# A change to a kernel

A Trainium2 kernel in raw Bass. Each change is traced through the code before it is run; then its result is given, and at the end why.

## The inputs

From the reference program:

~~~python
D_MODEL = 1024
BATCH = 1
SEQ = 256
DEPTH = 1
MLA_HEADS = 8
QK_NOPE_DIM = 64
QK_ROPE_DIM = 32
QK_HEAD_DIM = QK_NOPE_DIM + QK_ROPE_DIM
V_HEAD_DIM = 64
Q_LORA_RANK = 256
KV_LORA_RANK = 128
ROPE_THETA = 10000.0
Q_BLOCK = 128
MLA_OUT = MLA_HEADS * V_HEAD_DIM
MLA_IN = Q_LORA_RANK + KV_LORA_RANK + QK_ROPE_DIM
RWKV_HEADS = 8
RWKV_HEAD_DIM = 64
RWKV_DIM = RWKV_HEADS * RWKV_HEAD_DIM
DECAY_LORA = 64
ICLR_LORA = 64
VRES_LORA = 32
GATE_LORA = 128
RWKV_GN_EPS = 64e-5
RWKV_IN = 3 * RWKV_DIM + DECAY_LORA + ICLR_LORA + GATE_LORA
N_IN = MLA_IN + RWKV_IN
MIX_DIM = MLA_OUT + RWKV_DIM
N_EXPERTS = 32
TOP_K = 4
D_FF_EXPERT = D_MODEL
SWIGLU_LIMIT = 7.0
SWIGLU_ALPHA = 1.702
EXPERT_BLOCK = 128
DEEPNORM_ALPHA = (2 * DEPTH) ** 0.25
DEEPNORM_BETA = (8 * DEPTH) ** -0.25
LN_EPS = 1e-5
RMS_EPS = 1e-6
DEPTH_2 = 2
D_MIX = D_MODEL
HEAD_DIM = 64
FOX_WIDTH = D_MIX // 4
DIL_WIDTH = D_MIX // 4
HGRN_WIDTH = D_MIX // 2
FOX_HEADS = FOX_WIDTH // HEAD_DIM
HGRN_EXPAND = 128
def setup_inputs(seed=0):
    out = dict(first_inputs(seed))
    for name, value in second_inputs(seed + 1).items():
        if name != "x":
            out[name + "_2"] = value
    return out
def setup_inputs(seed=0):
    import zlib
    import numpy as np
    out = dict(_drawn_inputs(seed))
    spreads = {}
    factors = {'q_norm_g': 3.226,
     'kv_norm_g': 3.079,
     'mla_out_g': 2.913,
     'rwkv_w2': 4.918,
     'rwkv_a2': 3.145,
     'rwkv_k_k': 5.948,
     'rwkv_k_a': 5.257,
     'rwkv_gn_g': 4.098,
     'rwkv_gn_b': 4.517,
     'router_b': 3.451,
     'exp_b1': 7.83,
     'exp_b2': 5.177,
     'ffn1_norm_2': 4.718,
     'mix_norm_2': 4.033,
     'hgrn_lower_bounds_2': 32.443,
     'hgrn_out_norm_2': 24.764,
     'ffn2_norm_2': 5.658,
     'final_norm_2': 8.212}
    for name, (base, spread) in spreads.items():
        noise = np.random.default_rng([zlib.crc32(name.encode()), seed]).standard_normal(out[name].shape)
        drawn = base * np.exp(spread * noise) if base else spread * noise
        out[name] = jnp.asarray(drawn.astype(out[name].dtype))
    for name, factor in factors.items():
        out[name] = (out[name] * factor).astype(out[name].dtype)
    return out
~~~

## The kernel

This version passes the check below. Parts that the changes do not touch are left out, as marked.

~~~python
from contextlib import ExitStack
import numpy as np
import concourse.bass as bass
from concourse import mybir
ALU = mybir.AluOpType
ACT = mybir.ActivationFunctionType
F32 = mybir.dt.float32
F32R = mybir.dt.float32r
I32 = mybir.dt.int32
U8 = mybir.dt.uint8
AX_X = mybir.AxisListType.X
P = 128
T = 256
TT = T // P
D = 1024
DC = D // P
# ... lines 17 to 19 left out
QK = NOPE + ROPE
# ... lines 21 to 27 left out
E = 32
# ... lines 29 to 32 left out
LAYERS = 2
# ... lines 34 to 61 left out
NEG = -1.0e30
def shape_constants():
    i = np.arange(P)
    f = np.float32
    base, rwkv = {}, {}
    base["ident"] = np.eye(P)
    base["ones"] = np.ones((P, P))
    base["heads64"] = (i[:, None] // 64 == i[None] // 64)
    r = np.zeros((P, P))
# ... lines 71 to 74 left out
    base["rot_dil"] = r
    r = np.zeros((P, ROPE))
    for d in range(0, ROPE, 2):
        r[NOPE + d + 1, d] = -1
        r[NOPE + d, d + 1] = 1
    base["rot_mla"] = r
# ... lines 81 to 95 stand in the diff
    base["rev"] = np.tile(E - np.arange(E), (P, 1))
    inv = (np.float32(10000.0) ** (-np.arange(0, ROPE, 2, dtype=f) / f(ROPE))).astype(f)
    col = np.zeros((P, 1))
    col[NOPE:NOPE + ROPE, 0] = np.repeat(inv, 2)
    base["freq_mla"] = col
    inv = (np.float32(500000.0) ** (-np.arange(0, 16, 2, dtype=f) / f(16))).astype(f)
    col = np.zeros((P, 1))
# ... lines 103 to 105 left out
    base["freq_dil"] = col
    base["half_of"] = (i[:, None] // 32 % 2 == i[None] // 64)
    base["expert_of"] = (i[:, None] % 32 == np.arange(E)[None])
    same = i[:, None] // CH == i[None] // CH
# ... lines 110 to 123 left out
    at, where = 0, {}
    for name, a in parts.items():
        where[name] = (at, a.shape[1])
# ... lines 127 to 129 left out
BASE_AT, BASE_N = columns(BASE_PARTS)
RWKV_AT, RWKV_N = columns(RWKV_PARTS)
NLEV = 8
ROWS_A = [("emb_ln_g", 8), ("emb_ln_b", 8), ("ada_b", 48), ("q_norm_g", 2), ("kv_norm_g", 1), ("mla_out_g", 4),
          ("rwkv_mu", 14), ("rwkv_w0", 4), ("rwkv_a0", 4), ("rwkv_k_k", 4), ("rwkv_k_a", 4), ("rwkv_r_k", 4),
          ("rwkv_gn_g", 4), ("rwkv_gn_b", 4), ("ln1_g", 8)]
ROWS_B = [("ln1_b", 8), ("c", 8), ("ln2_g", 8), ("ln2_b", 8), ("ffn1_norm_2", 16), ("mix_norm_2", 16),
          ("hgrn_lower_bounds_2", 8), ("hgrn_out_norm_2", 8), ("ffn2_norm_2", 16), ("final_norm_2", 8)]
def row_places(rows, base):
    at, out = base, {}
# ... lines 140 to 147 left out
class Steps:
    def __init__(self, engine, sem, own):
        self.engine, self.sem, self.own, self.count = engine, sem, own, {}
    def tell(self, ins, name):
        self.count[name] = self.count.get(name, 0) + 1
        ins.then_inc(self.sem(name), 1)
    def step(self, ins, name=None):
        name = name or self.own
        self.tell(ins, name)
        self.engine.wait_ge(self.sem(name), self.count[name])
# ... lines 158 to 166 left out
    def sem(self, name):
        return self.pool[self.names.setdefault(name, len(self.names))]
# ... lines 169 to 175 left out
def build(nc, A, out, stop=None):
    with ExitStack() as ctx:
        names = {}
        def sb(name, shape, dt=F32, where=ctx):
            names[name] = names.get(name, 0) + 1
            if names[name] > 1:
                name = f"{name}_{names[name]}"
            return where.enter_context(nc.sbuf_tensor(name, shape, dt))
        xT = sb("xT", [P, DC, T])
        hT = sb("hT", [P, DC, T])
        base = sb("base", [P, BASE_N])
# ... lines 187 to 190 left out
        bank = [ctx.enter_context(nc.psum_tensor(f"bank{i}", [P, 512], F32)) for i in range(8)]
# ... lines 192 to 199 left out
        def const(name):
            at, n = BASE_AT[name]
            return base[:, at:at + n]
        ident, ones, heads64 = const("ident"), const("ones"), const("heads64")
# ... lines 204 to 207 left out
        def load_unit(sp, kind, n, src, c=None):
# ... lines 209 to 251 left out
        small = ctx.enter_context(nc.semaphore("small_weights_loaded"))
# ... lines 253 to 255 left out
        with ExitStack() as c1, Stage(nc, pool) as S:
            x_in = ps[:, 0:2 * D // T, :].rearrange("p (a c) t -> p a (c t)", a=TT)
            rows = sb("param_rows", [P, 2, P], where=c1)
# ... lines 259 to 264 left out
            h_parts = [sb(f"h_{part}", [P, DC, T], F32R, where=c1) for part in ("high", "low")]
            w_parts = [sb(f"w_{part}", [P, 3, DC, P], F32R, where=c1) for part in ("high", "low")]
# ... lines 267 to 282 left out
            def tile_low(dve, n):
                dve.wait_ge(sem("high_ready"), n + 1)
                nc.vector.tensor_tensor(w_parts[1][:, n % 3, :, :], tile_weights(n), w_parts[0][:, n % 3, :, :].bitcast(F32),
                                        ALU.subtract).then_inc(sem("low_ready"), 1)
            @S.block.sync
            def _(sp):
                sp.dma_start(rows[:, :, :], A["param_rows"].rearrange("(a p) d -> p a d", p=P)).then_inc(sem("rows_loaded"), 16)
                sp.dma_start(base[:, 0:FIRST], A["const_base"][:, 0:FIRST]).then_inc(sem("base_loaded"), 16)
                for a in range(TT):
                    sp.dma_start(x_in[:, a, :], A["x"][0][P * a:P * a + P, :]).then_inc(sem(f"x_loaded{a}"), 16)
                for n in range(ADA_THIRD):
                    load_ada(sp, 0, n)
                for n in range(IN_UNITS):
                    at = 0 if n == 0 else 416 + 256 * (n - 1)
                    load_unit(sp, "in", n, cols8(A["w_in"][0], at), DC)
                    if n == 0:
                        sp.dma_start(base[:, FIRST:BASE_N], A["const_base"][:, FIRST:BASE_N]).then_inc(small, 16)
# ... lines 300 to 302 left out
            def _(act):
                st = Steps(act, sem, "act_step")
                act.dma_start(w_kv[:, :, :], cols8(A["w_in"][0], QLORA, KVLORA + NOPE)).then_inc(sem("kv_loaded"), 16)
                act.dma_start(w_uq[:, :, :], A["w_uq"][0].rearrange("(c p) n -> p c n", p=P)).then_inc(small, 16)
                act.dma_start(w_uk[:, :], A["w_uk"][0]).then_inc(small, 16)
                act.dma_start(w_uv[:, :], A["w_uv"][0]).then_inc(small, 16)
                act.dma_start(posi[NOPE:QK, :], A["positions"].to_broadcast([ROPE, T])).then_inc(small, 16)
# ... lines 310 to 339 left out
            def _(dve):
# ... lines 341 to 365 left out
                dst, bias = mod_third(0)
# ... lines 367 to 386 left out
            def _(pe):
                pe.wait_ge(sem("base_loaded"), 16)
                pe.wait_ge(sem("rows_loaded"), 16)
                nc.tensor.transpose(bank[1][:, 0:N_B], rows[0:N_B, 1, :], ident[0:N_B, 0:N_B]).then_inc(sem("params_turned"), 1)
                nc.tensor.transpose(bank[0][:, 0:N_A], rows[0:N_A, 0, :], ident[0:N_A, 0:N_A]).then_inc(sem("params_turned"), 1)
# ... lines 392 to 420 left out
        KEYS = (P, T)
        AT_KEYS = (0, P)
        def attention(n, scale):
            def tensor(pe, S, lhs, rhs, v):
                sem = S.sem
                def scores(h):
                    if h >= 2:
                        pe.wait_ge(sem("masked"), h - 1)
# ... lines 429 to 431 left out
                def turn(h):
                    pe.wait_ge(sem("probs_scaled"), h + 1)
# ... lines 434 to 437 left out
                    ins.then_inc(sem("probs_turned"), 1)
# ... lines 439 to 453 left out
            def vector(dve, st, S, mask, dst):
# ... lines 455 to 460 left out
                    st.step(nc.vector.tensor_tensor(S.masked[:, b, :], bank[b][:, 0:3 * P], mask, ALU.add), "masked")
# ... lines 462 to 465 left out
                def divide(h):
# ... lines 467 to 469 left out
                    for a in range(TT):
                        part = S.probs[:, b, AT_KEYS[a]:AT_KEYS[a] + KEYS[a]]
                        ins = nc.vector.tensor_scalar(part, part, S.den[:, b, a:a + 1], None, ALU.mult)
                    st.tell(ins, "probs_scaled")
                def take(pair):
                    dve.wait_ge(sem("out_ready"), 2 * pair + 2)
# ... lines 476 to 485 left out
            def scalar(act, st, S):
                sem = S.sem
                def exps(h):
                    b = h % 2
                    act.wait_ge(sem("peak_ready"), h + 1)
                    if h >= 2:
                        act.wait_ge(sem("probs_turned"), h - 1)
# ... lines 493 to 498 left out
                for h in range(n):
                    act.wait_ge(sem("probs_turned"), h + 1)
# ... lines 501 to 507 left out
            S.masked = sb("masked", [P, 2, 3 * P], where=where)
            S.probs = sb("probs", [P, 2, 3 * P], where=where)
            S.turned = sb("turned", [P, 2, 3 * P], where=where)
            S.peak = sb("peak", [P, 2, TT], where=where)
            S.shift = sb("shift", [P, 2, TT], where=where)
            S.den = sb("den", [P, 2, TT], where=where)
# ... lines 514 to 522 left out
        with ExitStack() as c3, Stage(nc, pool) as S:
            sem = S.sem
            sq = sb("sq", [P, 4, T], where=c3)
            root = sb("root", [P, 2, T], where=c3)
# ... lines 527 to 530 left out
            posf = sb("posf", [QK, T], where=c3)
# ... lines 532 to 537 left out
            def _(sp):
                sp.dma_start(lora[0:64, :], A["rwkv_w2"][0]).then_inc(recurrence_in, 16)
                sp.dma_start(lora[64:128, :], A["rwkv_a2"][0]).then_inc(recurrence_in, 16)
                sp.dma_start(g2[:, :], A["rwkv_g2"][0]).then_inc(recurrence_in, 16)
                for n in range(ADA_THIRD):
                    load_ada(sp, 2, n)
                for n in range(8):
                    k = (n + 4) % 8
                    sp.wait_ge(used, UNIT[("ada2", n)] + 1)
                    sp.dma_start(ring[:, k, :], A["exp_w1"][0, 0, P * k:P * k + P, :]).then_inc(loaded[k], 16)
            @S.block.tensor
            def _(pe):
# ... lines 550 to 555 left out
                pe.wait_ge(sem("squares"), 2)
                for c in range(2):
                    nc.tensor.matmul(bank[6][:, 0:T], ones, sq[:, c, :], start=(c == 0), stop=(c == 1))
                nc.tensor.matmul(bank[7][:, 0:T], ones, sq[:, 2, :], start=True, stop=True).then_inc(sem("sums"), 1)
# ... lines 560 to 603 left out
                ins.then_inc(sem("sums"), 1)
# ... lines 605 to 609 left out
                act.wait_ge(sem("sums"), 1)
# ... lines 611 to 630 left out
                act.wait_ge(sem("sums"), 2)
                st.tell(nc.scalar.activation(root[:, 0, :], bank[6][:, 0:T], ACT.Sqrt, bias=1e-6, scale=1.0 / 512), "roots")
            @S.block.vector
            def _(dve):
# ... lines 635 to 659 left out
                dst, bias = mod_third(1)
# ... lines 661 to 672 left out
                dst, bias = mod_third(2)
# ... lines 674 to 698 left out
        with ExitStack() as c4, Stage(nc, pool) as S:
# ... lines 700 to 720 left out
                pe.wait_ge(sem("squares"), 1)
# ... lines 722 to 745 left out
            def _(act):
# ... lines 747 to 749 left out
                for m in range(HP):
                    act.wait_ge(sem("decay_ready"), m // 2 * 2 + 2)
                    ins = nc.scalar.activation(sig[:, T * m:T * m + T], bank[m // 2][:, T * (m % 2):T * (m % 2) + T], ACT.Sigmoid,
                                               bias=par("rwkv_w0", m))
                st.tell(ins, "acts_done")
                for m in range(HP):
                    act.wait_ge(sem("iclr_ready"), m // 2 * 2 + 2)
                    ins = nc.scalar.activation(iclr[:, T * m:T * m + T], bank[2 + m // 2][:, T * (m % 2):T * (m % 2) + T], ACT.Sigmoid,
                                               bias=par("rwkv_a0", m))
# ... lines 759 to 815 left out
        for half in range(2):
            with ExitStack() as c5, Stage(nc, pool) as S:
                sem = S.sem
                mats = [x.rearrange("p (s t) -> p s t", t=P) for x in ring_scratch]
                lt, a3, a2, a4, low, inv_t, inv, low_b = mats
# ... lines 821 to 848 left out
                def _(pe):
                    def token(a):
                        return slice(P * a, P * a + P)
                    for src, b0 in ((beta, 0), (kappa, 4)):
                        for h2 in range(2):
                            for hp in range(2):
                                for a in range(TT):
                                    rows = slice(64 * h2, 64 * h2 + 64)
# ... lines 857 to 859 left out
                    for h2 in range(2):
                        pe.wait_ge(sem("products_taken"), 2 * h2 + 1)
                        for hp in range(2):
                            for a in range(TT):
                                rows = slice(64 * h2, 64 * h2 + 64)
# ... lines 865 to 912 left out
                    for ph in range(2):
                        rows = slice(64 * ph, 64 * ph + 64)
# ... lines 915 to 919 left out
                    for ph in range(2):
                        rows = slice(64 * ph, 64 * ph + 64)
# ... lines 922 to 964 left out
                def _(act):
# ... lines 966 to 980 left out
                    for ph in range(2):
                        act.wait_ge(sem("m_ready"), ph + 1)
                        for h2 in range(2):
                            rows = slice(64 * h2, 64 * h2 + 64)
# ... lines 985 to 988 left out
                    for c in range(1, NCH):
                        act.wait_ge(sem("state_ready"), c)
                        for h2 in range(2):
                            rows = slice(64 * h2, 64 * h2 + 64)
# ... lines 993 to 997 left out
                def _(dve):
# ... lines 999 to 1016 left out
                    for q in range(2):
                        part = slice(4 * q, 4 * q + 4)
# ... lines 1019 to 1023 left out
                    for n, b in enumerate(LEVELS):
                        for q in range(2):
                            dve.wait_ge(sem("growth"), 2 * n + q + 1)
                            part = slice(4 * q, 4 * q + 4)
# ... lines 1028 to 1058 left out
        with ExitStack() as c6, Stage(nc, pool) as S:
# ... lines 1060 to 1067 left out
            def _(pe):
                for j in range(2):
                    nc.tensor.matmul(bank[j][:, :], heads64, flat(o[:, 2 * j:2 * j + 2, :]), start=True, stop=True).then_inc(sem("means"), 1)
                for j in range(2):
                    pe.wait_ge(sem("squares"), j + 1)
                    nc.tensor.matmul(bank[2 + j][:, :], heads64, flat(sq[:, 2 * j:2 * j + 2, :]), start=True, stop=True).then_inc(sem("vars"), 1)
            @S.block.scalar
            def _(act):
                for j in range(2):
                    act.wait_ge(sem("centered"), j + 1)
                    nc.scalar.activation(flat(sq[:, 2 * j:2 * j + 2, :]), flat(o[:, 2 * j:2 * j + 2, :]), ACT.Square).then_inc(sem("squares"), 1)
                for j in range(2):
                    act.wait_ge(sem("vars"), j + 1)
                    nc.scalar.activation(flat(sq[:, 2 * j:2 * j + 2, :]), bank[2 + j][:, :], ACT.Sqrt, bias=64e-5, scale=1.0 / 64).then_inc(sem("roots"), 1)
# ... lines 1082 to 1101 left out
        def layer_norm(S, x, g, b, root, sq, banks, after=None):
            sem = S.sem
            mean, var = bank[banks[0]][:, 0:T], bank[banks[1]][:, 0:T]
            def tensor(pe):
# ... lines 1106 to 1109 left out
                for c in range(DC):
                    if c % 4 == 0:
                        pe.wait_ge(sem("squares"), c // 4 + 1)
                    ins = nc.tensor.matmul(var, ones, sq[:, c, :], start=(c == 0), stop=(c == DC - 1))
                ins.then_inc(sem("var_ready"), 1)
            def scalar(act):
                for j in range(2):
                    act.wait_ge(sem("centered"), j + 1)
                    nc.scalar.activation(sq[:, 4 * j:4 * j + 4, :], x[:, 4 * j:4 * j + 4, :], ACT.Square).then_inc(sem("squares"), 1)
                act.wait_ge(sem("var_ready"), 1)
                nc.scalar.activation(root, var, ACT.Sqrt, bias=1e-5, scale=1.0 / D).then_inc(sem("root_ready"), 1)
                for c in range(DC):
                    act.wait_ge(sem("scaled"), c + 1)
                    nc.scalar.activation(x[:, c, :], x[:, c, :], ACT.Identity, bias=par(b, c)).then_inc(sem("normed"), 1)
# ... lines 1124 to 1140 left out
        with ExitStack() as c7, Stage(nc, pool) as S:
            sem = S.sem
            sq = sb("sq", [P, DC, T], where=c7)
            root = sb("root", [P, T], where=c7)
# ... lines 1145 to 1163 left out
            def _(pe):
# ... lines 1165 to 1194 left out
                nc.tensor.matmul(bank[5][:, 0:E], const("before"), chosen[:, 0, :], start=True, stop=True)
                nc.tensor.matmul(bank[5][:, E:2 * E], const("before"), chosen[:, 1, :], start=True, stop=False)
                nc.tensor.matmul(bank[5][:, E:2 * E], ones, chosen[:, 0, :], start=False, stop=True)
                nc.tensor.matmul(bank[5][:, 2 * E:3 * E], ones, chosen[:, 0, :], start=True, stop=False)
                nc.tensor.matmul(bank[5][:, 2 * E:3 * E], ones, chosen[:, 1, :], start=False, stop=True).then_inc(sem("ranks_ready"), 1)
# ... lines 1200 to 1212 left out
            def _(act):
                act.dma_start(w_r[:, :, :], A["router_w"][0].rearrange("(c p) e -> p c e", p=P)).then_inc(sem("router_loaded"), 16)
                act.dma_start(b_r[:, :], A["router_b"].to_broadcast([P, E])).then_inc(sem("router_loaded"), 16)
                act.dma_start(b2[:, :], A["exp_b2"][0]).then_inc(sem("router_loaded"), 16)
                for part in range(2):
                    for half in range(2):
                        at = 2 * E * part + E * half
                        act.dma_start(b1[at:at + E, :], A["exp_b1"][0, :, F_E * half:F_E * half + F_E]).then_inc(sem("b1_loaded"), 16)
# ... lines 1221 to 1227 left out
                nc.scalar.activation(work[:, :, :], work[:, :, :], ACT.Exp).then_inc(sem("exp_ready"), 1)
# ... lines 1229 to 1287 left out
        with ExitStack() as c8:
# ... lines 1289 to 1298 left out
            with nc.Fori(0, n_passes) as p, Stage(nc, pool) as S:
# ... lines 1300 to 1454 left out
                def _(dve):
# ... lines 1456 to 1514 left out
                    nc.vector.tensor_scalar(flat(rank[:, :, :]), flat(rank[:, :, :]), float(SLOTS), None, ALU.subtract)
        if stop == "experts":
            return
# ... lines 1518 to 1523 stand in the diff
        prods = sb("prods", [P, 4 * T])
# ... lines 1525 to 1531 stand in the diff
        U_FFN2 = U_OUT + WOUT_UNITS
        U_ALL = LAYERS * LAYER_UNITS
# ... lines 1534 to 1572 left out
        def split_low(dve, u, r=0):
            dve.wait_ge(high2, r * LOOP2 + (u + 1))
            nc.vector.tensor_tensor(w_bufs[1][u % BUFS], ring2[:, u % RING2, :], w_bufs[0][u % BUFS].bitcast(F32), ALU.subtract).then_inc(low2, 1)
        with ExitStack() as c9, Stage(nc, pool) as S:
            sem = S.sem
            sq = sb("sq", [P, DC, T], where=c9)
            root = sb("root", [P, T], where=c9)
            ln_pe, ln_act, ln_dve = layer_norm(S, xT, "ln2_g", "ln2_b", root[:, :], sq, (0, 1))
            @S.block.sync
            def _(sp):
# ... lines 1583 to 1590 stand in the diff
            @S.block.scalar
            def _(act):
# ... lines 1593 to 1595 left out
                ln_act(act)
                split_high(act, 1)
# ... lines 1598 to 1603 stand in the diff
                                                           ALU.mult, ALU.add), "x_ready")
                dve.wait_ge(sem("x_ready"), DC)
# ... lines 1606 to 1610 left out
        h_parts = [sb(f"h_{part}", [P, DC, T], F32R) for part in ("high", "low")]
        u_parts = [sb(f"u_{part}", [P, 2, 512], F32R) for part in ("high", "low")]
        silu = sb("silu", [P, 2, 512])
        root = sb("root", [P, T])
        r_tok = sb("r_tok", [P, TT])
        qk = sb("qk", [P, 8, T])
        vv = sb("vv", [P, 2, TT, T])
        qp = sb("qp", [P, 4, T])
        kr = sb("kr", [P, 4, T])
# ... lines 1620 to 1634 stand in the diff
        squares = hT
        tmp = silu[:, :, :].rearrange("p g (a t) -> p (g a) t", a=2)
# ... lines 1637 to 1643 stand in the diff
        pair = lambda ap: ap.rearrange("p (a t) -> p a t", a=2)
        def mix_part(part, c):
            return mix_parts[part][c // 4][:, c % 4, :]
        def phase(S, f, gain, first, flip):
            sem = S.sem
            total = bank[4 ^ flip][:, 0:T]
            def parts_high(act):
                for j in range(4):
# ... lines 1652 to 1655 left out
                    nc.scalar.activation(squares[:, 2 * j:2 * j + 2, :], xT[:, 2 * j:2 * j + 2, :], ACT.Square).then_inc(sem(f + "squares"), 1)
            def part_low(dve, c):
                dve.wait_ge(sem(f + "h_high"), c + 1)
                nc.vector.scalar_tensor_tensor(h_parts[1][:, c, :], xT[:, c, :], par(*gain(c)), h_parts[0][:, c, :].bitcast(F32),
                                               ALU.mult, ALU.subtract).then_inc(sem(f + "h_low"), 1)
            def parts_low(dve, update):
# ... lines 1662 to 1665 left out
                        part_low(dve, 2 * j - 2)
                        part_low(dve, 2 * j - 1)
# ... lines 1668 to 1678 stand in the diff
            def turn_root(dve):
                dve.wait_ge(sem(f + "root"), 1)
                nc.vector.reciprocal(root[:, :], root[:, :]).then_inc(sem(f + "rstd"), 1)
                dve.wait_ge(sem(f + "rstd"), 1)
            def first_unit(pe, u, multiply):
                for c in range(DC):
# ... lines 1685 to 1689 left out
                        pe.wait_ge(low2, u + 1)
                    multiply(1, c)
# ... lines 1692 to 1701 stand in the diff
            kind = [ffn_unit(n) for n in range(FFN_UNITS)]
            unit = {k: n for n, k in enumerate(kind)}
# ... lines 1704 to 1793 left out
            def _(dve):
# ... lines 1795 to 1798 left out
                def scale_silu(r, g):
                    dve.wait_ge(sem(f + "silu"), r * BODY + (g + 1))
                    nc.vector.tensor_tensor(pair(silu[:, g % 2, :]), pair(silu[:, g % 2, :]), two_roots, ALU.mult).then_inc(sem(f + "silu_scaled"), 1)
                def make_units(r, g):
# ... lines 1803 to 1806 left out
                    u, high, low = silu[:, g % 2, :], u_parts[0][:, g % 2, :], u_parts[1][:, g % 2, :]
                    nc.vector.tensor_tensor(u, u, bank_of("up", g)[:, :], ALU.mult).then_inc(sem(f + "u_made"), 1)
                    dve.wait_ge(sem(f + "u_made"), r * BODY + (g + 1))
                    nc.vector.tensor_copy(high, u).then_inc(sem(f + "u_high"), 1)
                    dve.wait_ge(sem(f + "u_high"), r * BODY + (g + 1))
                    nc.vector.tensor_tensor(low, u, high.bitcast(F32), ALU.subtract).then_inc(sem(f + "u_ready"), 1)
                def during(r, n):
# ... lines 1814 to 1822 left out
                    if n == 2:
                        turn_root(dve)
                        scale_gate(r, 0)
                        scale_silu(r, 0)
                        make_units(r, 0)
# ... lines 1828 to 1833 stand in the diff
                    for n in range(LOOP_AT, LOOP_AT + LOOP2):
# ... lines 1835 to 1845 left out
        TILE_OF = {"fq": 0, "fk": 2, "dq": 4, "dk": 6}
        UNIT_BANK = (0, 1, 2, 3, 2, 3, 2, 3, 2, 3, 3, 3, 2, 3)
# ... lines 1848 to 1858 stand in the diff
            out_unit = base_unit + MIX_UNITS
# ... lines 1860 to 1865 left out
            def _(gps):
                gps.wait_ge(sem(f + "total"), 1)
                nc.gpsimd.memset(at_[:, :, :, :], 0.0).then_inc(sem(f + "cleared"), 1)
            @S.block.tensor
            def _(pe):
                def multiply(n):
# ... lines 1872 to 1885 left out
                    if n == 0:
                        ins = first_unit(pe, u, one)
# ... lines 1888 to 1897 left out
                def forget(pe):
# ... lines 1899 to 1905 stand in the diff
                    nc.tensor.matmul(bk[2][:, :], const("rot_dil"), flat(qk[:, 4 + 2 * j:6 + 2 * j, :]), start=True, stop=True
                                     ).then_inc(sem(f + "partners"), 1)
                def scores(h):
                    if h == 0:
                        taken(pe, 4)
                        taken(pe, 5)
                        pe.wait_ge(sem(f + "fox_ready"), 1)
                    if h == 4:
                        pe.wait_ge(sem(f + "rotated"), 2)
                    if h >= 2:
                        pe.wait_ge(sem(f + "masked"), h - 1)
# ... lines 1917 to 1934 stand in the diff
                        taken(pe, 6)
# ... lines 1936 to 1939 left out
                    o = bk[5][64 * (h % 2):64 * (h % 2) + 64, :]
# ... lines 1941 to 1976 left out
                def hgrn_sums(j):
                    pe.wait_ge(sem(f + "o_taken"), j + 1)
                    nc.tensor.matmul(bk[7 - j][:, :], ones, flat(o_sq[:, 2 * j:2 * j + 2, :]), start=True, stop=True).then_inc(sem(f + "o_sums"), 1)
# ... lines 1980 to 2036 left out
                pe.wait_ge(sem(f + "masked"), 7)
# ... lines 2038 to 2046 left out
                pe.wait_ge(sem(f + "masked"), 8)
                out_part(3, tuple(range(DC)))
            @S.block.scalar
            def _(act):
# ... lines 2051 to 2072 left out
                def exps(h):
                    b = h % 2
                    act.wait_ge(sem(f + "peak"), h + 1)
# ... lines 2076 to 2082 stand in the diff
                    if h >= 2:
                        act.wait_ge(sem(f + "values"), h - 1)
                    st.tell(nc.scalar.activation(turned[:, h % 2, :], bk[4][:, 0:3 * P], ACT.Copy), f + "turned_taken")
                def mix_high(p):
                    act.wait_ge(sem(f + "values"), 2 * p + 2)
                    st.tell(nc.scalar.activation(mix_part(0, p), bk[5][:, 0:T], ACT.Copy), f + "mix_high")
                def take_hgrn(j):
                    act.wait_ge(sem(f + "o_ready"), j + 1)
                    nc.scalar.activation(flat(o_sq[:, 2 * j:2 * j + 2, :]), bk[7 - j][:, :], ACT.Square)
                    nc.scalar.activation(flat(o_hgrn[:, 2 * j:2 * j + 2, :]), bk[7 - j][:, :], ACT.Copy).then_inc(sem(f + "o_taken"), 1)
                def hgrn_roots(j):
                    act.wait_ge(sem(f + "o_sums"), j + 1)
                    nc.scalar.activation(flat(o_sq[:, 2 * j:2 * j + 2, :]), bk[7 - j][:, :], ACT.Sqrt, bias=1e-6, scale=1.0 / P).then_inc(sem(f + "o_roots"), 1)
# ... lines 2096 to 2137 left out
            def _(dve):
# ... lines 2139 to 2143 left out
                def take(n):
# ... lines 2145 to 2148 left out
                    dst = {"hf": fgt, "hq": qp, "hg": hg}.get(name, qk)
                    t0 = TILE_OF.get(name, 2 * j)
                    st.tell(nc.vector.tensor_tensor(dst[:, t0:t0 + 2, :], pair(bk[UNIT_BANK[n]][:, :]), two_roots, ALU.mult), f + "dve_took")
                def bounds(j):
                    dve.wait_ge(sem(f + "f_acted"), j + 1)
                    for h in (2 * j, 2 * j + 1):
                        nc.vector.tensor_scalar(fgt[:, h, :], fgt[:, h, :], one_less[:, h:h + 1], floor[:, h:h + 1], ALU.mult, ALU.add)
                        ins = nc.vector.tensor_scalar(kr[:, h, :], kr[:, h, :], one_less[:, h:h + 1], None, ALU.mult)
# ... lines 2157 to 2163 stand in the diff
                    dve.wait_ge(sem(f + "log_ready"), 1)
                    st.step(nc.vector.scalar_tensor_tensor(fz[:, 0, :], fz[:, 0, :], 0.0, fz[:, 1, :], ALU.min, ALU.subtract))
# ... lines 2166 to 2172 stand in the diff
                    st.step(nc.vector.tensor_tensor(tmp[:, 2 * j:2 * j + 2, :], pair(bk[2][:, :]), sin2, ALU.mult), f + "partner_taken")
                    st.step(nc.vector.tensor_tensor(q, q, cos2, ALU.mult))
                    st.tell(nc.vector.tensor_tensor(q, q, tmp[:, 2 * j:2 * j + 2, :], ALU.add), f + "rotated")
                def soften(h):
                    b = h % 2
# ... lines 2178 to 2192 stand in the diff
                def level(n):
                    dve.wait_ge(sem(f + "level_ready"), 2 * n + 2)
# ... lines 2195 to 2216 left out
                def take_cross():
                    dve.wait_ge(sem(f + "level_ready"), 2 * NLEV + 1)
                    dve.wait_ge(sem(f + "masked_in"), 2 * NLEV)
                    st.tell(nc.vector.tensor_copy(at_[:, :, 1, :], bk[6][:, :].rearrange("p (h t) -> p h t", h=4)), f + "at_ready")
# ... lines 2221 to 2228 left out
                                                               ALU.mult, ALU.mult), f + "hgrn_made")
                def hgrn_low(c):
# ... lines 2231 to 2242 stand in the diff
                    if n >= 3:
                        take(n - 1)
                    if n - 1 == 9:
                        rotate(0)
# ... lines 2247 to 2252 stand in the diff
                        take(1)
                        forget_logits()
                    if n == 3:
                        dve.wait_ge(sem(f + "r_turned"), 1)
                        st.tell(nc.vector.tensor_copy(r_tok[:, :], bk[4][:, T:2 * T:P]), f + "r_tok")
# ... lines 2258 to 2285 left out
            def next_update(dve, m, tell=None):
                dve.wait_ge(used2, out_unit + m + 1)
                xm = flat(xT[:, 2 * m:2 * m + 2, :])
                ins = nc.vector.tensor_tensor(xm, bk[OUT_BANK[m]][:, :], xm, ALU.add)
# ... lines 2290 to 2292 left out
        def tables(S):
            sem = S.sem
            def scalar(act):
                act.wait_ge(sem("angles_ready"), 1)
                nc.scalar.activation(rope2[:, :, :], rope2[:, :, :], ACT.Sin)
                act.wait_ge(sem("bounds_shifted"), 1)
# ... lines 2299 to 2307 stand in the diff
                st.step(nc.vector.tensor_tensor(soft[:, 2, :], raw[:, 0, :], raw[:, 1, :], ALU.max))
                st.step(nc.vector.tensor_tensor(soft[:, 0:2, :], raw, soft[:, 2:3, :].to_broadcast([P, 2, 4]), ALU.subtract), "bounds_shifted")
# ... lines 2310 to 2312 left out
                st.step(nc.vector.tensor_tensor(soft[:, 0:2, :], soft[:, 0:2, :], soft[:, 2:3, :].to_broadcast([P, 2, 4]), ALU.mult))
                st.step(nc.vector.tensor_tensor(soft[:, 3, :], soft[:, 0, :], soft[:, 1, :], ALU.add))
                st.step(nc.vector.tensor_tensor(lower[:, 0, :], soft[:, 0, :], soft[:, 0, :], ALU.subtract))
                st.step(nc.vector.tensor_tensor(lower[:, 1, :], soft[:, 3, :], soft[:, 0, :], ALU.subtract))
                st.step(nc.vector.tensor_scalar(lower[:, :, :], lower[:, :, :], 0.0, 1.0 - 1e-6, ALU.max, ALU.min))
            return scalar, vector
        for L in range(LAYERS):
            with Stage(nc, pool) as S:
# ... lines 2321 to 2323 left out
                def _(sp):
                    sp.dma_start(w_ff[:, :, :], A["w_in_2"][L, :, 768:772].rearrange("(c p) n -> p c n", p=P)).then_inc(S.sem("m_ff_loaded"), 16)
# ... lines 2326 to 2332 left out
        with ExitStack() as ce, Stage(nc, pool) as S:
# ... lines 2334 to 2338 left out
            def _(pe):
                for c in range(DC):
                    if c % 4 == 0:
                        pe.wait_ge(sem("squares"), c // 4 + 1)
# ... lines 2343 to 2351 left out
            def _(act):
                for j in range(2):
                    nc.scalar.activation(sq[:, 4 * j:4 * j + 4, :], xT[:, 4 * j:4 * j + 4, :], ACT.Square).then_inc(sem("squares"), 1)
                act.wait_ge(sem("total_ready"), 1)
                nc.scalar.activation(root[:, :], bank[0][:, 0:T], ACT.Sqrt, bias=1e-6, scale=1.0 / D).then_inc(sem("root_ready"), 1)
# ... lines 2357 to 2379 left out
def param_rows(inputs):
    rows = np.zeros((2 * P, P), np.float32)
# ... lines 2382 to 2386 left out
    return np.concatenate([np.asarray(a, np.float32) for a in parts.values()], 1)
def kernel(**inputs):
# ... lines 2389 to 2391 left out
    packed = {name for name, _ in ROWS_A + ROWS_B}
# ... lines 2393 to 2397 left out
    A = {n: nc.dram_tensor(f"in_{n}_dram", a.shape, mybir.dt.from_np(a.dtype), kind="ExternalInput").ap()
# ... lines 2399 to 2403 left out
~~~

## The check

Each version is built for the chip and then run in the instruction-level simulator with its race detector on. The run must end, and the outputs must be finite and agree with the reference within bounds. A version can fail by a data race, a semaphore race, a deadlock, NaN or inf, wrong values, a read of memory that it has not written, or a refusal by the build. The simulator fills memory that was never written with NaN and refuses most reads of bytes that still belong to an earlier tile.

## Change 1, to the kernel above

~~~diff
--- before.py
+++ after.py
@@ -81,15 +81,15 @@
     q = i[:, None, None] + P * np.arange(TT)[None, :, None]
     k = np.arange(T)[None, None, :]
     packed = lambda mask: np.concatenate([mask[:, 0, 0:P], mask[:, 1, :]], 1)
-    base["causal"] = np.where(k <= q, 0.0, NEG).reshape(P, -1)
     base["causal3"] = packed(np.where(k <= q, 0.0, NEG))
     gap = q - k
     count = (gap <= 128).astype(int) + (gap % 4 == 0) + (gap % 16 == 0)
     count = np.where(gap >= 0, count, 0)
-    base["dilated"] = np.where(count > 0, 8.0 * np.log(np.maximum(count, 1)), NEG).reshape(P, -1)
+    base["dilated3"] = packed(np.where(count > 0, 8.0 * np.log(np.maximum(count, 1)), NEG))
     sel = np.zeros((P, 4, P))
     for h in range(4):
         sel[h, h] = 1
+        sel[32 + h, h] = 1
     base["pick_head"] = sel.reshape(P, -1)
     base["before"] = (i[:, None] < i[None])
     base["slot"] = np.tile(np.arange(SLOTS), (P, 1))
@@ -1518,6 +1518,7 @@
         moe.close()
         to_experts.close()
         AHEAD = 2
+        FOX_ROWS = 36
         ring2 = sb("ring2", [P, RING2, SLOT])
         w_bufs = [[t[:, k, :] for k in range(AHEAD + 1)] for t in (sb(f"w_{part}", [P, AHEAD + 1, SLOT], F32R) for part in ("high", "low"))]
         posi2 = sb("posi2", [P, T], I32)
@@ -1525,7 +1526,7 @@
         levels = prods[:, 0:NLEV * P]
         rope2 = sb("rope2", [P, 2, T])
         lower = sb("lower", [P, 2, 4])
-        fox_bias = sb("fox_bias", [4, LAYERS])
+        fox_bias = sb("fox_bias", [FOX_ROWS, LAYERS])
         level_masks = sb("level_masks", [P, NLEV, P], U8)
         U_MIX = FFN_UNITS
         U_OUT = U_MIX + MIX_UNITS
@@ -1583,8 +1584,10 @@
                 for u in range(RING2):
                     load2(sp, u)
                 sp.dma_start(posi2[:, :], A["positions_2"].to_broadcast([P, T])).then_inc(small, 16)
-                sp.dma_start(fox_bias[:, :], A["fox_forget_bias_2"].rearrange("l h -> h l"), allow_slow_non_contiguous=True).then_inc(small, 16)
                 sp.dma_start(levels, A["const_levels"]).then_inc(small, 16)
+                sp.wait_ge(sem("bias_cleared"), 1)
+                for at in (0, 32):
+                    sp.dma_start(fox_bias[at:at + 4, :], A["fox_forget_bias_2"].rearrange("l h -> h l"), allow_slow_non_contiguous=True).then_inc(small, 16)
             @S.block.tensor
             def _(pe):
                 ln_pe(pe)
@@ -1598,6 +1601,7 @@
             @S.block.vector
             def _(dve):
                 st = Steps(dve, sem, "dve_step")
+                st.tell(nc.vector.memset(fox_bias[:, :], 0.0), "bias_cleared")
                 for m in range(DC):
                     dve.wait_ge(sem("x_scaled"), m // 4 + 1)
                     st.tell(nc.vector.scalar_tensor_tensor(xT[:, m, :], acc[:, m, :], mod[:, 40 + m:41 + m], xT[:, m, :],
@@ -1620,15 +1624,16 @@
         fgt = sb("fgt", [P, 4, T])
         hv = sb("hv", [P, TT, 512])
         hg = sb("hg", [P, 4, T])
-        fox_c = sb("fox_c", [P, T])
-        masked = sb("masked", [P, 2, TT, T])
-        probs = sb("probs", [P, 2, TT, T])
+        fox_parts = sb("fox_parts", [P, T], F32R)
+        pick_fox = sb("pick_fox", [P, 4, P], F32R)
+        masked = sb("masked", [P, 2, 3 * P])
+        probs = sb("probs", [P, 2, 3 * P])
         turned = sb("turned", [P, 2, 3 * P])
         peak = sb("peak", [P, 2, TT])
         shift = sb("shift", [P, 2, TT])
         den = sb("den", [P, 2, TT])
         w_ff = sb("w_ff", [P, DC, 4])
-        ff_parts = [sb(f"ff_{part}", [P, DC, 4], F32R) for part in ("high", "low")]
+        ff_parts = [sb(f"ff_{part}", [P, DC, FOX_ROWS], F32R) for part in ("high", "low")]
         one_less = sb("one_less", [P, 4])
         floor = sb("floor", [P, 4])
         soft = sb("soft", [P, 4, 4])
@@ -1637,7 +1642,7 @@
         o_sq = prods[:, :].rearrange("p (h t) -> p h t", h=4)
         o_hgrn = fgt
         at_ = hT[:, 2:8, :].rearrange("p c t -> p (c t)").rearrange("p (h b t) -> p h b t", h=4, b=3)
-        fz = masked[0:4, :, :, :].rearrange("p b a t -> p (b a) t")
+        fz = masked[0:FOX_ROWS, :, :].rearrange("p b n -> p (b n)").rearrange("p (r t) -> p r t", t=T)
         hgrn_parts = [sb(f"hgrn_{part}", [P, 4, T], F32R) for part in ("high", "low")]
         mix_parts = [[u_parts[part][:, :, :].rearrange("p g (a t) -> p (g a) t", a=2), hgrn_parts[part]] for part in range(2)]
         two_roots = root[:, :].unsqueeze(1).to_broadcast([P, 2, T])
@@ -1668,11 +1673,15 @@
                 part_low(dve, 6)
                 part_low(dve, 7)
             def add_up(pe):
-                for c in range(DC):
-                    if c % 2 == 0:
-                        pe.wait_ge(sem(f + "squares"), c // 2 + 1)
-                    ins = nc.tensor.matmul(total, ones, squares[:, c, :], start=(c == 0), stop=(c == DC - 1))
-                ins.then_inc(sem(f + "total"), 1)
+                pe.wait_ge(sem(f + "squares_added"), 3)
+                nc.tensor.matmul(total, ones, squares[:, 0, :], start=True, stop=True).then_inc(sem(f + "total"), 1)
+            def add_squares(dve):
+                dve.wait_ge(sem(f + "squares"), 4)
+                for i, n in enumerate((4, 2, 1)):
+                    if i:
+                        dve.wait_ge(sem(f + "squares_added"), i)
+                    nc.vector.tensor_tensor(squares[:, 0:n, :], squares[:, 0:n, :], squares[:, n:2 * n, :], ALU.add
+                                            ).then_inc(sem(f + "squares_added"), 1)
             def take_root(act):
                 act.wait_ge(sem(f + "total"), 1)
                 nc.scalar.activation(root[:, :], total, ACT.Sqrt, bias=1e-6, scale=1.0 / D).then_inc(sem(f + "root"), 1)
@@ -1692,10 +1701,10 @@
                     pe.wait_ge(sem(f + "h_low"), c + 1)
                     ins = multiply(2, c)
                 return ins
-            return parts_high, parts_low, add_up, take_root, turn_root, first_unit
+            return parts_high, parts_low, add_squares, add_up, take_root, turn_root, first_unit
         def ffn(S, f, L, base_unit, norm_name, first, flip, update, after, tables=None):
             sem = S.sem
-            parts_high, parts_low, add_up, take_root, turn_root, first_unit = phase(
+            parts_high, parts_low, add_squares, add_up, take_root, turn_root, first_unit = phase(
                 S, f, lambda c: (norm_name, L * DC + c), first, flip)
             G = FT // 2
             LOOP_AT, REPS = 5, 2
@@ -1828,6 +1837,8 @@
                 parts_low(dve, update)
                 for n in range(LOOP_AT):
                     during(0, n)
+                    if n == 0:
+                        add_squares(dve)
                 if tables:
                     tables[1](dve)
                 with dve.Fori(0, REPS) as r:
@@ -1848,11 +1859,8 @@
         OUT_BANK = (2, 3, 0, 1)
         def mixing(S, f, L, base_unit, flip, update):
             sem = S.sem
-            parts_high, parts_low, add_up, take_root, turn_root, first_unit = phase(
+            parts_high, parts_low, add_squares, add_up, take_root, turn_root, first_unit = phase(
                 S, f, lambda c: ("mix_norm_2", L * DC + c), False, flip)
-            causal = const("causal").rearrange("p (a k) -> p a k", a=TT)
-            dilated = const("dilated").rearrange("p (a k) -> p a k", a=TT)
-            pick_head = const("pick_head").rearrange("p (h t) -> p h t", h=4)
             bk = [bank[i ^ flip] for i in range(8)]
             on_act = [n for n, (name, _, _) in enumerate(MIX_ORDER) if name in ("fv", "dv", "hi")]
             on_dve = [n for n in range(MIX_UNITS) if n not in on_act]
@@ -1899,7 +1907,7 @@
                     pe.wait_ge(sem(f + "ff_low"), 1)
                     for k, (w, h) in enumerate(parts_of(ff_parts, h_parts)):
                         for c in range(DC):
-                            ins = nc.tensor.matmul(bk[5][0:4, 0:T], w[:, c, :], h[:, c, :], start=(k == 0 and c == 0), stop=(k == 2 and c == DC - 1))
+                            ins = nc.tensor.matmul(bk[5][0:FOX_ROWS, 0:T], w[:, c, :], h[:, c, :], start=(k == 0 and c == 0), stop=(k == 2 and c == DC - 1))
                     ins.then_inc(sem(f + "ff_ready"), 1)
                 def partner(j):
                     taken(pe, 8)
@@ -1917,18 +1925,18 @@
                     rows = slice(64 * (h % 2), 64 * (h % 2) + 64)
                     t0 = (0 if h < 4 else 4) + h // 2 % 2
                     for a in range(TT):
-                        b = bk[h % 2][:, T * a:T * a + T]
-                        ins = nc.tensor.matmul(b, qk[rows, t0, P * a:P * a + P], qk[rows, t0 + 2, :], start=True, stop=(h >= 4))
+                        b = bk[h % 2][:, AT_KEYS[a]:AT_KEYS[a] + KEYS[a]]
+                        ins = nc.tensor.matmul(b, qk[rows, t0, P * a:P * a + P], qk[rows, t0 + 2, 0:KEYS[a]], start=True, stop=(h >= 4))
                         if h < 4:
-                            ins = nc.tensor.matmul(b, pick_head[:, h, :], fox_c[:, :], start=False, stop=True)
+                            ins = nc.tensor.matmul(b, pick_fox[:, h, :], fox_parts[:, 0:KEYS[a]], start=False, stop=True)
                     ins.then_inc(sem(f + "scores"), 1)
                 def turn(h):
                     pe.wait_ge(sem(f + "probs_scaled"), h + 1)
                     if h:
                         pe.wait_ge(sem(f + "turned_taken"), h)
-                    nc.tensor.transpose(bk[4][:, 0:P], probs[:, h % 2, 0, 0:P], ident)
-                    nc.tensor.transpose(bk[4][:, P:2 * P], probs[:, h % 2, 1, 0:P], ident)
-                    nc.tensor.transpose(bk[4][:, 2 * P:3 * P], probs[:, h % 2, 1, P:T], ident).then_inc(sem(f + "probs_turned"), 1)
+                    for j in range(3):
+                        ins = nc.tensor.transpose(bk[4][:, P * j:P * j + P], probs[:, h % 2, P * j:P * j + P], ident)
+                    ins.then_inc(sem(f + "probs_turned"), 1)
                 def values(h):
                     pe.wait_ge(sem(f + "turned_taken"), h + 1)
                     if h == 0:
@@ -2076,7 +2084,8 @@
                     if h >= 2:
                         act.wait_ge(sem(f + "probs_turned"), h - 1)
                     for a in range(TT):
-                        st.tell(nc.scalar.activation(probs[:, b, a, :], masked[:, b, a, :], ACT.Exp, bias=shift[:, b, a:a + 1],
+                        at = slice(AT_KEYS[a], AT_KEYS[a] + KEYS[a])
+                        st.tell(nc.scalar.activation(probs[:, b, at], masked[:, b, at], ACT.Exp, bias=shift[:, b, a:a + 1],
                                                      scale=0.125, accum_out=den[:, b, a:a + 1]), f + "probs")
                 def take_turned(h):
                     act.wait_ge(sem(f + "probs_turned"), h + 1)
@@ -2157,7 +2166,7 @@
                     st.step(ins, f + "bounded")
                 def forget_logits():
                     dve.wait_ge(sem(f + "ff_ready"), 1)
-                    st.step(nc.vector.tensor_tensor(fz[:, 0, :], bk[5][0:4, 0:T], root[0:4, :], ALU.mult))
+                    st.step(nc.vector.tensor_tensor(fz[:, 0, :], bk[5][0:FOX_ROWS, 0:T], root[0:FOX_ROWS, :], ALU.mult))
                     st.step(nc.vector.tensor_scalar(fz[:, 0, :], fz[:, 0, :], fox_bias[:, L:L + 1], None, ALU.add))
                     st.tell(nc.vector.scalar_tensor_tensor(fz[:, 1, :], fz[:, 0, :], -1.0, fz[:, 0, :], ALU.mult, ALU.min), f + "minus_abs")
                 def forget_sums():
@@ -2166,7 +2175,9 @@
                     nc.vector.memset(fz[:, 2, :], 1.0)
                     st.step(nc.vector.memset(fz[:, 1, 0:1], 0.0))
                     st.step(nc.vector.tensor_tensor_scan(fz[:, 1, :], fz[:, 2, :], fz[:, 0, :], 0.0, ALU.mult, ALU.add))
-                    st.tell(nc.vector.tensor_scalar(fox_c[0:4, :], fz[:, 1, :], -8.0, None, ALU.mult), f + "fox_ready")
+                    st.step(nc.vector.tensor_scalar(fz[:, 0, :], fz[:, 1, :], -8.0, None, ALU.mult))
+                    st.step(nc.vector.tensor_copy(fox_parts[0:FOX_ROWS, :], fz[:, 0, :]))
+                    st.tell(nc.vector.tensor_tensor(fox_parts[32:36, :], fz[32:36, 0, :], fox_parts[32:36, :].bitcast(F32), ALU.subtract), f + "fox_ready")
                 def rotate(j):
                     q = qk[:, 4 + 2 * j:6 + 2 * j, :]
                     dve.wait_ge(sem(f + "partners"), j + 1)
@@ -2178,15 +2189,19 @@
                     dve.wait_ge(sem(f + "scores"), h + 1)
                     if h >= 2:
                         dve.wait_ge(sem(f + "probs"), 2 * (h - 1))
-                    st.step(nc.vector.tensor_tensor(masked[:, b, :, :], pair(bk[b][:, :]), causal if h < 4 else dilated, ALU.add), f + "masked")
-                    st.step(nc.vector.tensor_reduce(peak[:, b, :], masked[:, b, :, :], AX_X, ALU.max))
+                    st.step(nc.vector.tensor_tensor(masked[:, b, :], bk[b][:, 0:3 * P], const("causal3" if h < 4 else "dilated3"), ALU.add), f + "masked")
+                    for a in range(TT):
+                        ins = nc.vector.tensor_reduce(peak[:, b, a:a + 1], masked[:, b, AT_KEYS[a]:AT_KEYS[a] + KEYS[a]], AX_X, ALU.max)
+                    st.step(ins)
                     st.tell(nc.vector.tensor_scalar(shift[:, b, :], peak[:, b, :], -0.125, None, ALU.mult), f + "peak")
                 def scale(h):
                     b = h % 2
                     dve.wait_ge(sem(f + "probs"), 2 * h + 2)
                     st.step(nc.vector.reciprocal(den[:, b, :], den[:, b, :]))
-                    nc.vector.tensor_scalar(probs[:, b, 0, 0:P], probs[:, b, 0, 0:P], den[:, b, 0:1], None, ALU.mult)
-                    st.tell(nc.vector.tensor_scalar(probs[:, b, 1, :], probs[:, b, 1, :], den[:, b, 1:2], None, ALU.mult), f + "probs_scaled")
+                    for a in range(TT):
+                        part = probs[:, b, AT_KEYS[a]:AT_KEYS[a] + KEYS[a]]
+                        ins = nc.vector.tensor_scalar(part, part, den[:, b, a:a + 1], None, ALU.mult)
+                    st.tell(ins, f + "probs_scaled")
                 def mix_low(p):
                     dve.wait_ge(sem(f + "mix_high"), p + 1)
                     st.tell(nc.vector.tensor_tensor(mix_part(1, p), bk[5][:, 0:T], mix_part(0, p).bitcast(F32), ALU.subtract), f + "mix_low")
@@ -2231,12 +2246,15 @@
                     dve.wait_ge(sem(f + "hgrn_high"), c + 1)
                     st.tell(nc.vector.tensor_tensor(mix_part(1, 4 + c), o_hgrn[:, c, :], mix_part(0, 4 + c).bitcast(F32), ALU.subtract), f + "hgrn_low")
                 dve.wait_ge(sem(f + "ff_loaded"), 16)
-                st.step(nc.vector.tensor_copy(ff_parts[0][:, :, :], w_ff[:, :, :]))
-                st.tell(nc.vector.tensor_tensor(ff_parts[1][:, :, :], w_ff[:, :, :], ff_parts[0][:, :, :].bitcast(F32), ALU.subtract), f + "ff_low")
+                for at in (0, 32):
+                    ins = nc.vector.tensor_copy(ff_parts[0][:, :, at:at + 4], w_ff[:, :, :])
+                st.step(ins)
+                for at in (0, 32):
+                    ins = nc.vector.tensor_tensor(ff_parts[1][:, :, at:at + 4], w_ff[:, :, :], ff_parts[0][:, :, at:at + 4].bitcast(F32), ALU.subtract)
+                st.tell(ins, f + "ff_low")
                 parts_low(dve, update)
                 nc.vector.tensor_scalar(one_less[:, :], lower[:, L, :], -1.0, 1.0, ALU.mult, ALU.add)
                 nc.vector.tensor_scalar(floor[:, :], lower[:, L, :], LB_FLOOR, None, ALU.max)
-                st.step(nc.vector.memset(fox_c[:, :], 0.0))
                 for n in range(MIX_UNITS):
                     if n - 1 in SCORED:
                         soften(SCORED[n - 1])
@@ -2247,6 +2265,8 @@
                     if n - 1 == 10:
                         rotate(1)
                     split_low(dve, base_unit + n + AHEAD)
+                    if n == 0:
+                        add_squares(dve)
                     if n == 2:
                         turn_root(dve)
                         take(0)
@@ -2299,9 +2319,15 @@
                 nc.scalar.activation(soft[:, 0:2, :], soft[:, 0:2, :], ACT.Exp).then_inc(sem("bounds_exp"), 1)
             def vector(dve):
                 st = Steps(dve, sem, "table_step")
-                dve.wait_ge(small, 16 * 8)
-                posf, angle, turns = masked[:, 0, 0, :], masked[:, 0, 1, :], masked[:, 1, 0, :]
+                dve.wait_ge(small, 16 * 9)
+                scratch = masked[:, :, :].rearrange("p b n -> p (b n)")
+                posf, angle, turns = scratch[:, 0:T], scratch[:, T:2 * T], scratch[:, 2 * T:3 * T]
                 nc.vector.tensor_copy(flat(level_masks[:, :, :]), levels)
+                nc.vector.tensor_copy(pick_fox[:, :, :], const("pick_head").rearrange("p (h t) -> p h t", h=4))
+                nc.vector.tensor_scalar(fox_parts[:, :], const("pick_head")[:, 0:T], 0.0, None, ALU.mult)
+                for part in ff_parts:
+                    ins = nc.vector.tensor_scalar(part[:, :, :], const("ones")[:, 0:DC].unsqueeze(2).to_broadcast([P, DC, FOX_ROWS]), 0.0, None, ALU.mult)
+                st.step(ins)
                 st.step(nc.vector.tensor_copy(posf, posi2[:, :]))
                 rope_tables(dve, st, posf, const("freq_dil"), angle, turns, rope2[:, 0, :], rope2[:, 1, :])
                 raw = par("hgrn_lower_bounds_2", 0, 8).rearrange("p (l c) -> p l c", l=LAYERS)
~~~

### Trace

1. The hunks in order:
- Constants: `causal` goes, `dilated` [P,512] becomes `dilated3` [P,384], and `pick_head` gains row 32+h.
- `FOX_ROWS = 36`; `fox_bias` becomes [36,2].
- The sync stage loads `fox_bias` twice, after `bias_cleared`; DVE clears it first.
- `fox_c` becomes `fox_parts` (F32R), and `pick_fox` is new. `masked` and `probs` are [P,2,384]; `ff_parts` is [P,8,36]; `fz` is 36 rows of `masked`.
- `add_squares` on DVE with semaphore `squares_added`; `add_up` is one matmul.
- Mixing: logits use `bk[5][0:36]`; scores, turn, exps, soften and scale use the packed layout.
- `ff_parts` copies go at columns 0 and 32; the `fox_c` memset step is removed.
- Tables: `small` wait is 16*9, scratch views are flat, and `pick_fox`, `fox_parts` and `ff_parts` are initialised.

2. Space per partition. Base columns fall by 512+128 = 640, or 2560 B. `masked` and `probs` fall by 1024 B each. `pick_fox` adds 2048 B, and `ff_parts` adds 2*8*32*4 = 2048 B. The net is -512 B, so this cannot overflow where the old version fitted.

3. Does the `small` count reach 144? Increments: base rest, `w_uq`, `w_uk`, `w_uv`, `posi` make 5; `posi2`, `levels` and two `fox_bias` loads make 9. 9*16 = 144, the full total, so no partial DMA can satisfy it. The clearing memset signals `bias_cleared` as the first printed instruction of the DVE block, before any wait on sync's later work. Both DMAs wait for it, and DVE reads the bias after the 144 wait. No cycle and no race.

4. Are all operands of the 36-row logits written? Tables zero `part[:, :, :]` over [P,8,36] from the finite `ones`. Each layer then writes 0:4 and 32:36. DVE signals `ff_low` after them, and PE waits for it. Output rows 4 to 31 are sums of zeros. `root[0:36]` exists on all rows. `fox_bias` is zero on rows 4 to 31. Thus those `fz` rows hold z = 0 and finite logs; the ACT lines that make the logs are left out, but the consumer `fz[:, 0, :], fz[:, 1, :]` takes the same whole-row view.

5. Accumulation flags with M = 36: the zero region becomes quadrants 0 and 1 of bank `bk[5]`. Is some live group in quadrant 1? UNIT_BANK uses only 0 to 3, and `total` is `bank[4 ^ flip]`, that is `bk[4]`. `values` writes `bk[5]` only after `turned_taken`, which follows scores, which follow `fox_ready`. Nothing printed is live there.

6. `fz` geometry: 2*384 = 768 = 3*256, so rows 0, 1 and 2 fit exactly. The scan writes row 1; step; row 0 = -8*row 1; step; `fox_parts[0:36]` is the rounded copy; step; rows 32:36 = `fz` minus the rounded value. Both SBUF inputs start at partition 32, the same quadrant, so the Trainium skill's (VectorE: DVE Perf Modes) cross-quadrant hazard does not arise. In-place elementwise with equal addresses is sound. Rows 4 to 31 of `fox_parts` are nonzero but finite.

7. The pick matmul: `pick_fox[:, h, :]` has ones at rows h and 32+h only. Its result is high_h + low_h, because rows 32:36 of `fz` repeat 0:4. Rows 36 to 127 of `fox_parts` come from `pick_head`*0, written. For the other rows 0 times finite is 0. `pick_head` is exactly 0 or 1, so F32R holds it. PE waits for `fox_ready` at h = 0, and its DVE producer comes later in DVE order than the tables.

8. Scores: a = 0 writes columns 0:128 with keys 0:128; a = 1 writes 128:384 with keys 0:256. The second `start=True` clears the bank's bits but not data, by the Trainium skill (PSUM — Partial Sum Buffer), and group a = 0 is already closed. 384 fp32 fit a bank of 512. For h = 7 the rows are 64:128 and `t0` = 5, unchanged. Keys 128:256 for a = 0 were all masked under both masks (gap < 0), so dropping them loses nothing.

9. Soften: `packed` gives [P,384] in the same order as the bank. `masked` is signalled once per head, so PE's `h - 1`, 7 and 8 counts hold. Peaks cover 0:128 and 128:384. The step waits for the later reduce; VectorE is strict FIFO, so the earlier one is also done. Exps signal `probs` twice per head, matching `2 * h + 2`. Turn uses blocks 0, 1, 2 = (q0,k0), (q1,k0), (q1,k1), the same as the old three transposes.

10. Scale: the reciprocal is stepped before use; the tell on the second multiplication covers the first in FIFO order. PE waits for `probs_scaled`.

11. `add_squares`: waits for `squares` = 4, all eight chunks. n = 4: 0:4 += 4:8. n = 2 waits for 1. n = 1 waits for 2. PE waits for 3 and multiplies chunk 0 by ones, the same sum. GpSimd's `memset(at_)` over chunks 2:8 waits for `total`, which follows all three additions, so the old protection still holds. ACT's squares are per phase, with no ACT writer of them after count 4 in that phase.

12. Can `add_squares` deadlock? DVE reaches it after `split_low(base_unit + 0 + 2)`, which needs ACT's `split_high` of that unit. If ACT waited for `total` before that split, a cycle would form. The ACT order and the place of `add_up` are left out. The buffer for unit u+2 in three buffers was last used by u-1, so that split needs nothing of the current PE unit. `turn_root` sits at n == 2 on DVE, after this point, so no printed cycle exists. In ffn it runs once, before the hardware loop, so counts do not repeat.

13. The removed `st.step(memset(fox_c))` also waited for `one_less` and `floor`. Their reader `bounds` needs a taken unit. `take(0)` comes only after `turn_root`, which waits for `rstd`, an own later DVE increment. FIFO completion then covers both writes. That hole is filled.

14. Tables scratch: posf, angle, turns are 0:256, 256:512 and 512:768, disjoint and inside 768. The `st.step(ins)` on the last zeroing covers the earlier ones. The `ff_parts` broadcast reads one SBUF tensor and is legal on VectorE. Later per-layer copies are on the same engine, and PE's reads of layer 0 are in an earlier Stage.

15. Remaining unseen matters: the semaphore pool must hold one more name per phase, and `FIRST` and any other use of `causal` or of the 4-D `masked` are left out. No printed line fails on them.

16. Weighing: no fault is found. The riskiest new access is the DVE fold of `squares` in memory that GpSimd later clears; `gps.wait_ge(sem(f + "total"), 1)` behind `squares_added` 3 closes it. The leftover risk is the hidden ACT order in step 12 and the pool size. The version is expected to pass.

Verdict before the run: it passes the check (chance of passing: 82 in 100).

### Result

The version passed the check. It also gave the right result on a Trainium2 chip.

## Why change 1 passed

A near version failed with a data race:

~~~text
PsumBankConflict: PSUM bank conflict (core 0): PE WRITE(bank1) and the earlier PE WRITE(bank1) both use PSUM bank 1, partitions 0-31, and nothing orders them: the earlier instruction is PE instruction #5523 and engine PE is only synchronized with PE instructions through #5463. PSUM collision: two Tensor Engine matmuls from different row tiles (stationary operands at SBUF partitions 64 and 0, tiling mode 64x128) write the same PSUM bank quadrant (partitions 0-127 and 0-127) without ordering. The PE array runs different row tiles of one tiling mode concurrently; on trn2 this is NRT error 1004 (PSUM_COLLISION) at 4 or more fp32 columns per matmul and silently wrong sums at 1-2 columns.
[cut]
~~~

From that version to this one:

~~~diff
--- before.py
+++ after.py
@@ -1625,6 +1625,6 @@
         hv = sb("hv", [P, TT, 512])
         hg = sb("hg", [P, 4, T])
-        fox_parts = sb("fox_parts", [FOX_ROWS, T], F32R)
-        pick_fox = sb("pick_fox", [FOX_ROWS, 4, P], F32R)
+        fox_parts = sb("fox_parts", [P, T], F32R)
+        pick_fox = sb("pick_fox", [P, 4, P], F32R)
         masked = sb("masked", [P, 2, 3 * P])
         probs = sb("probs", [P, 2, 3 * P])
@@ -2177,5 +2177,5 @@
                     st.step(nc.vector.tensor_tensor_scan(fz[:, 1, :], fz[:, 2, :], fz[:, 0, :], 0.0, ALU.mult, ALU.add))
                     st.step(nc.vector.tensor_scalar(fz[:, 0, :], fz[:, 1, :], -8.0, None, ALU.mult))
-                    st.step(nc.vector.tensor_copy(fox_parts[:, :], fz[:, 0, :]))
+                    st.step(nc.vector.tensor_copy(fox_parts[0:FOX_ROWS, :], fz[:, 0, :]))
                     st.tell(nc.vector.tensor_tensor(fox_parts[32:36, :], fz[32:36, 0, :], fox_parts[32:36, :].bitcast(F32), ALU.subtract), f + "fox_ready")
                 def rotate(j):
@@ -2324,5 +2324,6 @@
                 posf, angle, turns = scratch[:, 0:T], scratch[:, T:2 * T], scratch[:, 2 * T:3 * T]
                 nc.vector.tensor_copy(flat(level_masks[:, :, :]), levels)
-                nc.vector.tensor_copy(pick_fox[:, :, :], const("pick_head")[0:FOX_ROWS, :].rearrange("p (h t) -> p h t", h=4))
+                nc.vector.tensor_copy(pick_fox[:, :, :], const("pick_head").rearrange("p (h t) -> p h t", h=4))
+                nc.vector.tensor_scalar(fox_parts[:, :], const("pick_head")[:, 0:T], 0.0, None, ALU.mult)
                 for part in ff_parts:
                     ins = nc.vector.tensor_scalar(part[:, :, :], const("ones")[:, 0:DC].unsqueeze(2).to_broadcast([P, DC, FOX_ROWS]), 0.0, None, ALU.mult)
~~~

The break was closest in `scores`. For odd heads below 4, `qk[rows, t0, P * a:P * a + P]` starts at partition 64 with 64 rows. The next matmul adds the forget bias into the same columns of the same bank, with only PE queue order between them.

This version declares `pick_fox = sb("pick_fox", [P, 4, P], F32R)` and `fox_parts = sb("fox_parts", [P, T], F32R)`. The bias matmul therefore contracts over 128 partitions and takes all row groups, so it is not a second row tile of the 64-row mode.

In the near version both had `FOX_ROWS`, 36 partitions, starting at 0. Its message names stationary operands at partitions 64 and 0, mode 64x128, bank 1. The pair is likely the head-1 or head-3 `qk` matmul and its bias matmul, in either order. The deciding rule is in the message and in the Trainium skill (PSUM — Partial Sum Buffer): different row tiles may not write one bank at once.

Full height needs written rows: `fox_parts[:, :]` is set from `const("pick_head")[:, 0:T]` times 0.0, and `pick_fox` copies all 128 rows, zero beyond row 35. The chip run of this version was right; no chip run of the near version is shown.

The trace in hindsight. The deciding risk was not tested. Steps 7 and 8 prove the operand values and bank columns of the bias matmul, but not its row tile beside `qk` at partition 64.

Step 16 ranks the DVE fold as the riskiest new access without having weighed the row tile of the bias matmul. No printed line makes the fold unsafe, but the near version failed at row tiles, and the 128-partition declarations keep this version clear of that fault. Step 7's written-row check is correct and covers the other half of that choice.

Recounted: step 2's net -512 B, step 3's 9*16 = 144 and step 6's 768 columns all hold. Step 11's claim about ACT writers, step 12's ACT order and step 15's pool size rested on left-out lines; the pass settles them for this build.

To carry over. When a change alters the partition count of a matmul operand that accumulates into a bank also written from partition 64, work out both row tiles and tiling modes. If it is widened to 128 partitions to avoid two row tiles, check that every added row is written and contributes zero.
